# A change to a kernel

A Trainium2 kernel in raw Bass. Each change is traced through the code before it is run; then its result is given, and at the end why.

## The inputs

From the reference program:

~~~python
D_MODEL = 2048
BATCH = 1
SEQ = 256
DEPTH = 1
MEM_LEN = 256
MIX_W = D_MODEL
LRU_W = MIX_W // 4
LRU_BLOCKS = 4
LRU_CONV = 4
LRU_C = 8.0
ML_W = 3 * MIX_W // 8
ML_HEADS = 4
ML_DH = ML_W // ML_HEADS
ML_QKV_BLOCK = 4
ML_CONV = 4
ML_CHUNK = 128
MO_W = MIX_W - LRU_W - ML_W
MO_HEADS = 6
MO_DH = MO_W // MO_HEADS
MOBA_BLOCK = 256
MOBA_TOPK = 3
MOBA_Q_CHUNK = 16
XA_HEADS = 4
XA_DH = 128
XA_W = XA_HEADS * XA_DH
RMS_EPS = 1e-6
LN_EPS = 1e-5
NEG_INF = -1e30
SPLIT_SIZES = (LRU_W, LRU_W, ML_W, ML_W, ML_W, ML_HEADS, ML_HEADS, MO_W, MO_W, MO_W, MO_W)
IN_COLS = sum(SPLIT_SIZES)
SPLIT_POINTS = tuple(int(v) for v in np.cumsum(SPLIT_SIZES)[:-1])
DEPTH_2 = 2
GRID_W = 64
CTX_LEN = 256
N_MIXERS = 2
N_POOL_LAYERS = (DEPTH_2 + N_MIXERS - 1) // N_MIXERS
N_MLA_LAYERS = DEPTH_2 // N_MIXERS
POOL_WIDTH = D_MODEL
POOL_GROUPS = 4
POOL_GROUP_DIM = POOL_WIDTH // POOL_GROUPS
POOL_WINDOWS = (2, 4, 8, 16)
MLA_HEADS = 16
Q_LORA_RANK = 512
KV_LORA_RANK = 512
Q_BLOCK = 128
def setup_inputs(seed=0):
    out = dict(first_inputs(seed))
    for name, value in second_inputs(seed + 1).items():
        if name != "x":
            out[name + "_2"] = value
    return out
def setup_inputs(seed=0):
    import zlib
    import numpy as np
    out = dict(_drawn_inputs(seed))
    spreads = {}
    factors = {'mix_norm_g': 2.87,
     'lru_ba': 8.0,
     'lru_bx': 8.0,
     'ml_conv_b': 5.031,
     'ml_bi': 64.0,
     'ml_norm_g': 7.864,
     'xa_norm_g': 8.0,
     'mem_norm_g': 8.0,
     'ada_b_2': 3.274,
     'pool_b_grp_2': 8.0,
     'mla_q_norm_2': 3.429}
    for name, (base, spread) in spreads.items():
        noise = np.random.default_rng([zlib.crc32(name.encode()), seed]).standard_normal(out[name].shape)
        drawn = base * np.exp(spread * noise) if base else spread * noise
        out[name] = jnp.asarray(drawn.astype(out[name].dtype))
    for name, factor in factors.items():
        out[name] = (out[name] * factor).astype(out[name].dtype)
    return out
~~~

## The kernel

This version passes the check below. Parts that the changes do not touch are left out, as marked.

~~~python
from contextlib import ExitStack
import numpy as np
import concourse.bass as bass
from concourse import mybir
F32 = mybir.dt.float32
F32R = mybir.dt.float32r
ACT = mybir.ActivationFunctionType
ALU = mybir.AluOpType
AX = mybir.AxisListType
P = 128
T = 256
D = 2048
KD = D // P
GW = 512
KC = 4
# ... lines 16 to 18 left out
class Product:
    def __init__(self, name, w, chunks, groups, tiles, seqs, kind, k_groups=1, stride=GW, width=None, pack=None,
                 half=0, src="xs", dest=None, col0=0, korder=None, banks=8):
        self.name, self.w = name, w
        self.chunks = chunks
        self.groups = groups
        self.tiles = tiles
        self.seqs = seqs
        self.kind = kind
        self.stride = stride
        self.width = width or tiles * P
        self.pack = pack
        self.half = half
        self.src = src
        self.dest = dest
        self.col0 = col0
        self.korder = korder or list(range(chunks))
        self.banks = banks
        self.primed = 0
RINGS = {8: [0, 1, 2, 3, 5, 6, 7], 5: [0, 1, 2, 3, 7], 6: [0, 1, 2, 3, 6, 7], 4: [0, 1, 2, 3]}
def plan(steps):
    chunk = tile = turn = 0
    banks = 8
    count = {"dve": 0, "act": 0}
    last = {}
    for p in steps:
        p.chunk0, p.tile0 = chunk, tile
        p.freed = "act" if p.kind in ("copy1", "copy2", "grp", "gain1", "gain2") else "dve"
        p.free0 = count[p.freed]
        chunk += p.chunks * p.groups
        tile += (p.tiles - 1) * p.groups
        p.bank, p.bank_wait = {}, {}
        if p.banks != banks:
            turn, banks = 0, p.banks
        for i in range(p.groups):
            for n in range(p.tiles):
                if p.banks == 2:
                    bank = 2 * (i % 2) + n // 2
                    count[p.freed] += 1
                    p.bank[i, n], p.bank_wait[i, n] = bank, None if n % 2 else last.get(bank)
# ... lines 59 to 65 stand in the diff
                last[bank] = (p.freed, count[p.freed])
    return chunk
def vectors(a):
    v = lambda ap: ap.rearrange("(k p) -> k p", p=P)
    m = lambda ap: ap.rearrange("j (k p) -> (j k) p", p=P)
    return [
# ... lines 72 to 75 left out
        ("ada_b0", v(a["ada_b_2"][0]), 48), ("ada_b1", v(a["ada_b_2"][1]), 48),
# ... lines 77 to 94 left out
class Steps:
    def __init__(self, sem, order):
        self.sem, self.order, self.done = sem, {key: n + 1 for n, key in enumerate(order)}, 0
        self.chain = None
    def inc(self, ins, *key):
        self.done += 1
        assert self.order[key] == self.done, (key, self.order[key], self.done)
        ins.then_inc(self.sem, 1)
        if self.chain:
            self.chain.wait_ge(self.sem, self.done)
    def wait(self, eng, *key):
        eng.wait_ge(self.sem, self.order[key])
def build(nc, a, out):
# ... lines 108 to 110 left out
    mw_in, mw_out, mw_uq, mw_ukv = a["mla_w_in_2"][0], a["mla_w_out_2"][0], a["mla_w_uq_2"][0], a["mla_w_ukv_2"][0]
# ... lines 112 to 121 left out
    pgate = [Product(f"pgate{g}", pw_in, 4, 1, 4, 2, "gate2", dest=("y", 4 * g), col0=D + g * GW, banks=6) for g in range(4)]
    po = Product("po", pw_out, 4, 4, 4, 2, "gain2", src="mixed", dest=("y", 0), korder=[3, 2, 1, 0], banks=6)
    ckv = Product("ckv", mw_in, 4, 1, 4, 2, "copy2", dest=("y", 4), col0=GW, banks=6)
    kr = Product("kr", mw_in, 4, 1, 1, 2, "copy2", dest=("kr", 0), col0=2 * GW, width=64, pack="twice", banks=6)
    cq = Product("cq", mw_in, 4, 1, 4, 1, "copy1", dest=[32, 34, 36, 38], banks=6)
    GATES = [48 + 2 * k for k in range(8)] + [49 + 2 * k for k in range(8)]
    mg01 = Product("mg01", mw_in, 4, 2, 4, 1, "gate1", dest=GATES[0:8], col0=1088, banks=6)
    mg23 = Product("mg23", mw_in, 4, 2, 4, 1, "gate1", dest=GATES[8:16], col0=1088 + 2 * GW, banks=6)
    Q_SETS = [[44, 45, 46], [71, 72, 73]]
    KV_SETS = [[32, 34, 36, 38], [40, 67, 42, 69]]
# ... lines 132 to 138 stand in the diff
        products += [uq[j], ukv[j]]
    products += [mo]
    plan(products)
    ada = {win_a: 1, xo: 1, po: 2}
    ada.update({p: 1 for p in pu})
    ada.update({p: 2 for p in pg + pgate + uq + ukv})
    SPARSE = {kv: {(0, 2): 1, (0, 3): 1, (1, 0): 1, (1, 1): 1},
              win_c: {divmod(c, 4): n for c, n in ((3, 1), (7, 1), (8, 1), (9, 1), (10, 2), (11, 1), (12, 1), (15, 1),
# ... lines 147 to 159 left out
    with ctx:
        def sb(name, shape, dt=F32):
            return ctx.enter_context(nc.sbuf_tensor(name, shape, dt))
        def sem(name):
            return ctx.enter_context(nc.semaphore(name))
        all_steps = []
        def steps(name, order):
            st = Steps(sem(name), order)
            all_steps.append((name, st))
            return st
        BIG = sb("big", [P, NB, T])
        XS_AT = nc.sbuf_base
        XS = sb("operand", [P, KD, 2, 2 * T], F32R)
        PS_AT = nc.sbuf_base
        PS = sb("operand_small", [P, KC, 2, 2 * T], F32R)
        XSF = nc.alloc_sbuf_tensor_at("scratch", [P, KD, 2, 2 * T], F32, offset=XS_AT)
        PSF = nc.alloc_sbuf_tensor_at("scratch_small", [P, KC, 2, 2 * T], F32, offset=PS_AT)
        RAW = sb("raw", [P, 2, KC, GW])
        HI = sb("w_high", [P, 2, KC, GW], F32R)
        LO = sb("w_low", [P, 2, KC, GW], F32R)
        ARAW = sb("ada_raw", [P, 2, 2, GW])
        ACC = sb("ada_acc", [P, 2, GW])
        PICK = sb("row_picker", [P, 95])
# ... lines 183 to 185 left out
        for name, _, n in VEC:
# ... lines 187 to 192 left out
        MODS = sb("modulations", [P, 6, KD])
        SC = sb("silu_c", [P, 2, KD])
        ident = sb("ident", [P, P])
        ones = sb("ones", [P, P])
        RST = sb("rstd", [P, T])
        small = sb("small", [P, 64])
        EPS = small[:, 60:61]
        EPSLN = small[:, 61:62]
        EPSSQ = small[:, 62:63]
        PB = [ctx.enter_context(nc.psum_tensor(f"bank{i}", [P, 512], F32)) for i in range(8)]
        raw_ready = [[sem(f"raw_ready{n}{h}") for h in range(2)] for n in range(2)]
        hi_ready, lo_ready, chunk_done, tile_done = sem("hi_ready"), sem("lo_ready"), sem("chunk_done"), sem("tile_done")
        dve_freed, act_freed = sem("bank_freed_dve"), sem("bank_freed_act")
# ... lines 206 to 212 stand in the diff
        tok_in = [[sem(f"tok_in{q}{n}") for n in range(4)] for q in range(3)]
        tr_done, tr_free = sem("transposed"), sem("transpose_moved")
        hf_ready, xh_ready, xs_ready = sem("normed"), sem("operand_high"), sem("operand_ready")
        out_done, md = sem("out_done"), sem("modulation_step")
        tile = lambda t: BIG[:, t, :]
        def spare(n):
            return XSF[:, n // 2, n % 2, T:2 * T]
# ... lines 220 to 222 left out
        def sp_chunk(sp, p, i, j):
            c = p.chunk0 + p.chunks * i + j
            slot = c % 2
            cols = slice(p.col0 + p.stride * i, p.col0 + p.stride * i + p.width)
            for h in range(2):
                if c >= 2:
                    sp.wait_ge(lo_ready, 2 * (c - 2) + h + 1)
# ... lines 230 to 239 stand in the diff
        def packed(p):
            if p.pack == "heads":
                def nope(buf, raw):
                    if raw:
                        return buf[:, :, 0:384].rearrange("p k (a n) -> p k a n", a=2)[:, :, :, 0:P]
                    return buf[:, :, 0:2 * P].rearrange("p k (a n) -> p k a n", a=2)
# ... lines 246 to 253 left out
        def act_high(act, p, i, j):
            c = p.chunk0 + p.chunks * i + j
            slot = c % 2
            for h in range(2):
                act.wait_ge(raw_ready[slot][h], 16 * (c // 2 + 1))
                if c >= 2:
                    act.wait_ge(chunk_done, 2 * (c - 2) + h + 1)
# ... lines 261 to 264 left out
        def dve_low(dve, p, i, j):
            c = p.chunk0 + p.chunks * i + j
            slot = c % 2
            for h in range(2):
# ... lines 269 to 273 left out
                ins.then_inc(lo_ready, 1)
        def wait_tile(eng, p, i, n):
            if n < p.tiles - 1:
                eng.wait_ge(tile_done, p.tile0 + n + 1 + (p.tiles - 1) * i)
            else:
                eng.wait_ge(chunk_done, 2 * (p.chunk0 + p.chunks + p.chunks * i))
        def dest_ap(p, i, n):
            if isinstance(p.dest, list):
                if p.seqs == 1:
                    return tile(p.dest[p.tiles * i + n])
                return BIG[:, p.dest[n]:p.dest[n] + 2, :].rearrange("p a t -> p (a t)")
            if isinstance(p.dest, tuple):
                where, t0 = p.dest
                if where == "pool_u":
                    return UPAD[:, n]
                if where == "kr":
                    return KRT[:, :]
                base = YT0 + 2 * (t0 + n)
                if isinstance(i, int):
                    base += 2 * p.tiles * i
                    return BIG[:, base:base + 2, :].rearrange("p a t -> p (a t)")
                return BIG[:, bass.ds(base + 2 * p.tiles * i, 2), :].rearrange("p a t -> p (a t)")
            base = p.dest + n
            if isinstance(i, int):
                return BIG[:, base + p.tiles * i, :]
            return BIG[:, bass.ds(base + p.tiles * i, 1), :].rearrange("p a t -> p (a t)")
        def act_evac(act, p, i, only=None):
            for n in range(p.tiles) if only is None else [only]:
                if p.kind == "copy1":
                    wait_tile(act, p, i, n)
                    nc.scalar.activation(dest_ap(p, i, n), PB[p.bank[i, n]][:, 0:T], ACT.Copy).then_inc(act_freed, 1)
                elif p.kind == "copy2":
# ... lines 306 to 308 left out
                    if p.dest[0] == "pool_u":
                        if p.dest[1] < 3:
                            act.wait_ge(split_lo, splits[f"pp{p.dest[1] + 1}"] + n + 1)
                        src = src.rearrange("p (s t) -> p s t", s=2)
                        d = d[:, :, 8:8 + T]
                    nc.scalar.activation(d, src, ACT.Copy).then_inc(act_freed, 1)
                elif p.kind == "grp":
# ... lines 316 to 319 left out
                    nc.scalar.activation(dest_ap(p, i, n), PB[p.bank[i, n]][:, :], ACT.Identity,
                                         bias=PBS[:, k:k + 1], scale=V["pool_s"][:, k:k + 1]).then_inc(act_freed, 1)
                elif p.kind == "gain2":
                    wait_tile(act, p, i, n)
                    k, d, bank = 4 * i + n, dest_ap(p, i, n), PB[p.bank[i, n]]
                    if k == 0:
                        act.wait_ge(md, GATES0)
                    for q in range(2):
                        nc.scalar.activation(d[:, q * T:(q + 1) * T], bank[:, q * T:(q + 1) * T], ACT.Copy,
                                             scale=MODS[:, 4 + q, k:k + 1])
# ... lines 330 to 344 stand in the diff
                elif p.kind == "gate2":
                    wait_tile(act, p, i, n)
                    if p is pgate[2]:
                        act.wait_ge(split_lo, splits["pp0"] + 4)
                    elif p is not pgate[3]:
                        act.wait_ge(resid, p.steps0 - 4 + n + 1)
                    nc.scalar.activation(GT(p, n), PB[p.bank[i, n]][:, :], ACT.Sigmoid).then_inc(gate_ready, 1)
        def dve_evac(dve, p, i, only=None):
            for n in range(p.tiles) if only is None else [only]:
                d = dest_ap(p, i, n)
                if p.kind == "gate1":
                    dve.wait_ge(gate_ready, p.gate0 + p.tiles * i + n + 1)
                    nc.vector.tensor_tensor(d, d, PB[p.bank[i, n]][:, 0:T], ALU.mult).then_inc(dve_freed, 1)
                elif p.kind == "add1":
                    wait_tile(dve, p, i, n | 1 if p.banks == 2 else n)
                    nc.vector.tensor_tensor(d, own_half(p, PB[p.bank[i, n]], n), d, ALU.add).then_inc(dve_freed, 1)
                elif p.kind == "root1":
                    wait_tile(dve, p, i, n)
                    nc.vector.tensor_tensor(d, PB[p.bank[i, n]][:, 0:T], RST[:, :], ALU.mult).then_inc(dve_freed, 1)
                elif p.kind == "gate2":
                    dve.wait_ge(gate_ready, p.gate0 + n + 1)
                    nc.vector.tensor_tensor(GT(p, n), GT(p, n), PB[p.bank[i, n]][:, :], ALU.mult).then_inc(dve_freed, 1)
                    dve.wait_ge(dve_freed, p.free0 + n + 1)
                    nc.vector.tensor_tensor(d, GT(p, n), d, ALU.mult).then_inc(resid, 1)
        def dve_unit(dve, u):
            part, us = u % 8, u % 2
# ... lines 371 to 382 stand in the diff
                    ins.then_inc(ada_link, 1)
        def dve_ada(dve, p, i, j):
# ... lines 385 to 421 stand in the diff
        def own_half(p, bank, n):
            at = T * (n % 2) if p.banks == 2 else 0
            return bank[:, at:at + T]
        def pe_block(pe, p, i, j, n, k):
            slot = (p.chunk0 + p.chunks * i + j) % 2
            bank = PB[p.bank[i, n]]
            kk = p.korder[j] * KC + k
            hi, lo = HI[:, slot, k, n * P:(n + 1) * P], LO[:, slot, k, n * P:(n + 1) * P]
            first, last = j == 0 and k == 0, j == p.chunks - 1 and k == KC - 1
            if p.seqs == 1:
                x, out_ = (XS if p.src == "xs" else PS)[:, kk, :, p.half * T:(p.half + 1) * T], own_half(p, bank, n)
                first = first and not (p.banks == 2 and n % 2)
            elif p.src == "mixed":
                x, out_ = PS[:, kk - 12] if kk >= 12 else XS[:, kk], bank[:, :]
            else:
                x, out_ = (XS if p.src == "xs" else PS)[:, kk], bank[:, :]
            pe.matmul(out_, hi, x[:, 0, :], start=first, stop=False, skip_group_check=True)
# ... lines 439 to 446 stand in the diff
            c = p.chunk0 + p.chunks * i + j
            for h in range(2):
                pe.wait_ge(lo_ready, 2 * c + h + 1)
                for n in range(p.tiles):
                    if j == 0 and h == 0:
                        pe_bank(pe, p, i, n)
                    for k in (2 * h, 2 * h + 1):
                        ins = pe_block(pe, p, i, j, n, k)
                    if n == p.tiles - 1:
                        ins.then_inc(chunk_done, 1)
                    elif h == 1 and j == p.chunks - 1:
                        ins.then_inc(tile_done, 1)
            if slab is not None:
                pe_ada(pe, slab)
        def pe_half(pe, p, j, seq, tiles, last):
            c = p.chunk0 + j
            for h in range(2):
                pe.wait_ge(lo_ready, 2 * c + h + 1)
                for n in tiles:
                    if seq and h == 0:
                        pe_bank(pe, p, 0, n)
                    for k in (2 * h, 2 * h + 1):
                        slot, kk = c % 2, p.korder[j] * KC + k
# ... lines 470 to 474 left out
                if last and n == p.tiles - 1:
                    ins.then_inc(chunk_done, 1)
        def pe_tile(pe, p, n):
            if n == 0:
                pe.wait_ge(lo_ready, 2 * p.chunk0 + 1)
            pe_bank(pe, p, 0, n)
            for k in range(KC):
                if n == 0 and k == 2:
                    pe.wait_ge(lo_ready, 2 * p.chunk0 + 2)
                ins = pe_block(pe, p, 0, 0, n, k)
            if n == p.tiles - 1:
                ins.then_inc(chunk_done, 2)
            else:
                ins.then_inc(tile_done, 1)
# ... lines 489 to 540 left out
        TURNED_BANK = {0: [5, 6], 1: [5, 6], 2: [6]}
        def tok(q):
            return BIG[:, TOKT[q]:TOKT[q] + 16, :].rearrange("p (a k) t -> p a (k t)", a=2)
        def sp_turn(sp, q, src):
            for part in range(4):
                cols = slice(512 * part, 512 * (part + 1))
                sp.dma_start(tok(q)[:, :, cols], src[:, cols].rearrange("(a p) f -> p a f", p=P)).then_inc(tok_in[q][part], 16)
        def pe_turn(pe, q, kk):
            n, banks = 8 * q + kk, TURNED_BANK[q]
            pe.wait_ge(tok_in[q][kk // 2], 16)
            if n >= len(banks):
                pe.wait_ge(tr_free, n - len(banks) + 1)
# ... lines 553 to 556 left out
        def act_turn(act, q, kk):
            banks = TURNED_BANK[q]
            act.wait_ge(tr_done, 8 * q + kk + 1)
            d = BIG[:, XDEST[q] + 2 * kk:XDEST[q] + 2 * kk + 2, :].rearrange("p k t -> p (k t)")
            nc.scalar.activation(d, PB[banks[kk % len(banks)]][:, :], ACT.Copy).then_inc(tr_free, 1)
# ... lines 562 to 568 left out
        def act_norm_high(act, n, first=0, last=None):
            for k in range(first, n["nk"] if last is None else last):
                act.wait_ge(hf_ready, n["hf0"] + k + 1)
                if n["shift"] is None:
                    nc.scalar.activation(n["dst"](k, 0), hf_tile(n, k), ACT.Copy).then_inc(xh_ready, 1)
                else:
                    nc.scalar.activation(n["dst"](k, 0), hf_tile(n, k), ACT.Identity, bias=n["shift"](k)).then_inc(xh_ready, 1)
        def dve_operand(dve, n, first, last):
            def low(k):
# ... lines 578 to 581 left out
                else:
                    nc.vector.scalar_tensor_tensor(lo, hf, n["shift"](k), hi, ALU.add, ALU.subtract).then_inc(xs_ready, 1)
# ... lines 584 to 586 left out
                nc.vector.scalar_tensor_tensor(hf_tile(n, k), src_tiles(n, k), n["gain"](k), n["rst"],
                                               ALU.mult, ALU.mult).then_inc(hf_ready, 1)
# ... lines 589 to 614 left out
        sc_act, vec_turned = sem("silu_c_sigmoid"), sem("vectors_turned")
# ... lines 616 to 871 left out
        def act_lru_tap(act, b):
            lru_tap.inc(nc.scalar.activation(xc(b), tile(LX + b), ACT.Identity, bias=V["lru_conv_b"][:, b:b + 1],
                                             scale=V["lru_conv_w"][:, 12 + b:13 + b]), "c3", b)
# ... lines 875 to 880 left out
            lru_dve.inc(v.scalar_tensor_tensor(sp4, spz, 2.0, spt, ALU.mult, ALU.add), "sp")
# ... lines 882 to 957 left out
        def act_rates(act):
            s = nc.scalar.activation
            mg_dve.wait(act, "bm")
            mg_act.inc(s(rows(25).rearrange("p (c l) -> p c l", c=2), rB.rearrange("p (c l) -> p c l", c=2), ACT.Exp,
                         scale=-1.0), "em")
# ... lines 963 to 1051 left out
        def act_ml_tap(act, i):
            ml_tap.inc(nc.scalar.activation(UCT(i), tile(U + i), ACT.Identity, bias=V["ml_conv_b"][:, i:i + 1],
                                            scale=V["ml_conv_w"][:, 18 + i:19 + i]), "c3", i)
# ... lines 1055 to 1078 left out
        def pe_project(pe, i):
# ... lines 1080 to 1087 left out
            st.inc(pe.matmul(PB[6][:, T:T + P], UCT(i)[:, 0:P], BD(3 * i + 1), start=True, stop=True,
                             skip_group_check=True), "k", i)
# ... lines 1090 to 1104 left out
        CS_BANK = [5, 6, 7, 5]
# ... lines 1106 to 1116 left out
        def pe_states(pe, h):
            bank = PB[CS_BANK[h]]
# ... lines 1119 to 1121 left out
            for n, (t, r0, r1, off) in enumerate(segs(h)):
                w = WK(h)[:, off:off + r1 - r0]
                pe.matmul(bank[r0:r1, 256 * n:256 * n + DH], w, VTV[:, 0, DH * h:DH * (h + 1)], start=True, stop=True,
                          skip_group_check=True)
                ins = pe.matmul(bank[r0:r1, 256 * n + DH:256 * n + 193], w, ones[:, 0:1], start=True, stop=True,
                                skip_group_check=True)
# ... lines 1128 to 1494 left out
        def act_attn(act, A):
# ... lines 1496 to 1502 left out
            for h in range(A.heads):
# ... lines 1504 to 1507 left out
                for qt in range(2):
                    src = A.L(h)[:, qt, :] if A.biased else PB[5][:, qt * T:(qt + 1) * T]
                    A.act.inc(s(A.L(h)[:, qt, :], src, ACT.Exp, bias=m[:, qt:qt + 1], scale=scale_o,
                                accum_out=m[:, 2 + qt:3 + qt]), "e", h, qt)
# ... lines 1512 to 1559 left out
                dve_split(dve, "mo" if A.gates else "xo", h, tile(A.outs[h]), out_operand(A, h, 1), out_operand(A, h, 0))
# ... lines 1561 to 1574 left out
        def pe_moba(pe, c):
# ... lines 1576 to 1610 left out
            if c == 0:
                pe.wait_ge(act_freed, win_c.free0 + 24)
# ... lines 1613 to 1629 left out
        def act_moba(act, c):
# ... lines 1631 to 1635 left out
            def exponentials(h):
# ... lines 1637 to 1639 left out
                for qt in range(2):
                    mb_act.inc(s(ML(h)[:, qt, :], ML(h)[:, qt, :], ACT.Exp, bias=mb_stat(h)[:, qt:qt + 1], scale=scale_o,
                                 accum_out=mb_stat(h)[:, 2 + qt:3 + qt]), "e", h, qt)
# ... lines 1643 to 1665 left out
                    act_split(act, "mo", h, tile(MZ[h]), mo_operand(h, 0))
# ... lines 1667 to 1669 left out
                    act_split(act, "mo", h, tile(MZ[h]), mo_operand(h, 0))
        def dve_moba(dve, c):
# ... lines 1672 to 1702 left out
                output(4)
            else:
                for h in range(4):
                    dve_split(dve, "mo", h, tile(MZ[h]), mo_operand(h, 1), mo_operand(h, 0))
                output(5)
                for h in (4, 5):
# ... lines 1709 to 1715 stand in the diff
            four_cols = lambda ap: ap.rearrange("p (b n) -> p b n", n=4)
            for w in range(2):
                v.tensor_tensor(four_cols(MODS[:, 2 + w, :]), turned(turn)[:, w, 0:4, :], four_cols(V[f"ada_b{l}"][:, 0:16]), ALU.add).then_inc(md, 1)
                v.tensor_tensor(four_cols(MODS[:, w, :]), turned(turn)[:, w, 4:8, :], four_cols(V[f"ada_b{l}"][:, 16:32]), ALU.add).then_inc(md, 1)
                mdc[0] += 2
                dve.wait_ge(md, mdc[0])
                v.scalar_tensor_tensor(MODS[:, w, :], MODS[:, w, :], 1.0, V[f"pre{l}"], ALU.add, ALU.mult).then_inc(md, 1)
                mdc[0] += 1
        GFS = MODS[:, 4, :]
        def dve_final_gains(dve):
            v = nc.vector
            dve.wait_ge(md, mdc[0])
            v.tensor_tensor(MODS[:, 0, :], MODS[:, 0, :], V["final_g"], ALU.mult).then_inc(md, 1)
            v.tensor_tensor(GFS, V["final_g"], V["final_g"], ALU.mult).then_inc(md, 1)
            mdc[0] += 2
        def dve_gates(dve, l, turn):
            v = nc.vector
            dve.wait_ge(rows_turned, turn + 1)
            four_cols = lambda ap: ap.rearrange("p (b n) -> p b n", n=4)
            for w in range(2):
                v.tensor_tensor(four_cols(MODS[:, 4 + w, :]), turned(turn)[:, w, 8:12, :], four_cols(V[f"ada_b{l}"][:, 32:48]), ALU.add).then_inc(md, 1)
                mdc[0] += 1
                dve.wait_ge(md, mdc[0])
                v.tensor_tensor(MODS[:, 4 + w, :], MODS[:, 4 + w, :], V[f"post{l}"], ALU.mult).then_inc(md, 1)
                mdc[0] += 1
# ... lines 1741 to 1749 left out
        def pe_mixo(pe):
# ... lines 1751 to 1761 left out
            for c in range(8):
                i, j = divmod(c, 2)
                if c < 2:
                    pe.wait_ge(split_lo, splits["mo"] + (2, 6)[c])
# ... lines 1766 to 1782 left out
        def act_mixo(act):
            s = nc.scalar.activation
            def operand(i):
                for n in range(4):
                    k = 4 * i + n
                    act.wait_ge(dve_freed, mixo.free0 + k + 1)
# ... lines 1789 to 1792 left out
            act.wait_ge(split_lo, splits["mo"] + 6)
# ... lines 1794 to 1809 left out
            for j in range(4):
# ... lines 1811 to 1816 left out
                if j == 2:
                    act.wait_ge(chunk_done, 2 * (mixo.chunk0 + 8))
                    act_norm_high(act, norms["pre0c"], 0, 4)
                if j == 3:
                    act_norm_high(act, norms["pre0c"], 4, 8)
                    act.wait_ge(md, MODS0)
# ... lines 1823 to 1825 left out
        def dve_mixo(dve):
# ... lines 1827 to 1842 left out
            for j in range(4):
# ... lines 1844 to 1852 left out
                if j >= 2:
                    ctx_dve.wait(dve, "r")
                    dve.wait_ge(md, MODS0)
# ... lines 1856 to 1880 left out
        def act_xo(act):
            def squares(i):
                for n in range(4):
                    k = 4 * i + n
                    act.wait_ge(dve_freed, xo.free0 + k + 1)
# ... lines 1886 to 1916 left out
        PADW = T + 16
        UPAD = flat[:, 64 * T:64 * T + 4 * 2 * PADW].rearrange("p (n s t) -> p n s t", n=4, s=2)
# ... lines 1919 to 1921 left out
        PBS = small[:, 0:16]
# ... lines 1923 to 1934 left out
        def dve_pool(dve, g, n):
# ... lines 1936 to 1941 left out
            src, width = UPAD[:, n], PADW
# ... lines 1943 to 2266 left out
        def pe_latents(pe):
            xs = lambda n, k: pe.wait_ge(xs_ready, norms[n]["xs0"] + k)
            def sums(bank, src, c0=0):
                for k in range(4):
                    ins = pe.matmul(PB[bank][:, c0:c0 + T], ones[:, :], BIG[:, src + k, :], start=k == 0, stop=k == 3,
                                    skip_group_check=True)
# ... lines 2273 to 2296 left out
            for i in range(2):
                for j in range(4):
# ... lines 2299 to 2307 left out
                    if i == 1 and j == 1:
                        post_act.wait(pe, "rkv")
                        pe.wait_ge(rope_in, 48)
                        pe.wait_ge(act_freed, kr.free0 + 1)
# ... lines 2312 to 2316 left out
        rope_in = sem("rope_in")
# ... lines 2318 to 2343 left out
        wide = lambda t: BIG[:, t:t + 2, :].rearrange("p a t -> p (a t)")
        k_of = lambda j, h: wide(KV_SETS[j % 2][2 * h])
        v_of = lambda j, h: wide(KV_SETS[j % 2][2 * h + 1])
        before = lambda j, u, n: divmod(4 * j + u - n, 4)
        def pe_pairs(pe):
            def scores(a, u):
                h, qt = u // 2, u % 2
                bank, r = PB[5 + u % 2], slice(64 * h, 64 * h + 64)
# ... lines 2352 to 2374 left out
                for kt in range(4):
                    ins = pe.matmul(PB[4][:, 0:P], VA[u // 2][:, kt, :], PPT[u % 2][:, kt * P:(kt + 1) * P],
                                    start=kt == 0, stop=kt == 3)
                la_pe.inc(ins, "o", a, u)
            for j in range(10):
                products_on, a = j < 8, j - 1
# ... lines 2381 to 2391 stand in the diff
                    output(j - 2, 3)
                if att:
                    pe.wait_ge(act_freed, uq[a].free0 + 3)
                    pe.wait_ge(act_freed, ukv[a].free0 + 4)
                    if a:
                        la_act.wait(pe, "e", a - 1, 2)
# ... lines 2398 to 2497 left out
        def dve_pairs(dve):
# ... lines 2499 to 2515 left out
            for j in range(10):
                a = j - 1
                att, on = 0 <= a < 8, j < 8
                if j >= 2:
                    output(j - 2, 3)
                    la_act.wait(dve, "hi", j - 2)
                    st.inc(v.tensor_sub(XS[:, 2 * j - 4:2 * j - 2, 1, 0:T], OT, XS[:, 2 * j - 4:2 * j - 2, 0, 0:T].bitcast(F32)),
                           "lo", j - 2)
                if j == 9:
                    dve_low(dve, mo, 1, 0)
                if att:
# ... lines 2527 to 2533 stand in the diff
                if att:
                    maxima(a, 0)
                if 0 < j < 8:
                    dve_low(dve, ukv[j], 0, 0)
                if j == 8:
                    dve_low(dve, mo, 0, 1)
# ... lines 2540 to 2570 left out
        def sp_pairs(sp):
            sp_chunk(sp, uq[0], 0, 0)
            sp_chunk(sp, ukv[0], 0, 0)
            for j in range(8):
                sp_chunk(sp, uq[j + 1] if j < 7 else mo, 0, 0)
                sp_unit(sp, UNITS[uq[j].name, 0, 0][0])
                if j < 7:
                    sp_chunk(sp, ukv[j + 1], 0, 0)
                else:
                    sp_chunk(sp, mo, 0, 1)
                sp_unit(sp, UNITS[uq[j].name, 0, 0][1])
                sp_unit(sp, UNITS[ukv[j].name, 0, 0][0])
                sp_unit(sp, UNITS[ukv[j].name, 0, 0][1])
# ... lines 2584 to 2600 stand in the diff
                xt_act.wait(pe, "c", n - 1)
# ... lines 2602 to 2616 stand in the diff
                for j in range(4):
                    c = 4 * i + j
# ... lines 2619 to 2687 stand in the diff
        STAGES = ["front", "middle", "mixo", "cross", "xo", "latents",
                  "pairs", "mo"]
        def run(eng, me, stage_fn):
            for name in STAGES:
                stage_fn[name](eng)
                if name not in ("middle", "pairs", "mo"):
                    stage_end(eng, me)
        @block.sync
        def _(sp):
            sp_front(sp)
            sp_product(sp, win_c)
            for p in [mixa, mixo, xq, xo] + pool_chain + [cq, mg01, ckv, kr, mg23]:
                sp_product(sp, p)
            sp_pairs(sp)
            for c in range(2, 16):
                sp_chunk(sp, mo, *divmod(c, 4))
            sp_out(sp)
        @block.gpsimd
        def _(pool):
# ... lines 2707 to 2712 stand in the diff
                if name.endswith("_act"):
                    st.chain = act
            stages_ = dict(front=act_front, middle=act_middle, mixo=act_mixo,
                           cross=lambda e: act_attn(e, xa_att), xo=act_xo, latents=act_latents, pairs=act_pairs, mo=act_mo)
            run(act, "act", stages_)
        @block.vector
        def _(dve):
# ... lines 2720 to 2722 left out
            stages_ = dict(front=dve_front, middle=dve_middle,
                           mixo=dve_mixo, cross=lambda e: dve_attn(e, xa_att), xo=dve_xo, latents=dve_latents, pairs=dve_pairs,
                           mo=dve_mo)
            run(dve, "dve", stages_)
        @block.tensor
        def _(pe):
# ... lines 2729 to 2731 left out
def constants():
# ... lines 2733 to 2737 left out
    axis, part, f = (p % 64) // 32, (p % 32) // 16, p % 16
# ... lines 2739 to 2769 left out
~~~

## The check

Each version is built for the chip and then run in the instruction-level simulator with its race detector on. The run must end, and the outputs must be finite and agree with the reference within bounds. A version can fail by a data race, a semaphore race, a deadlock, NaN or inf, wrong values, a read of memory that it has not written, or a refusal by the build. The simulator fills memory that was never written with NaN and refuses most reads of bytes that still belong to an earlier tile. The race detector takes semaphore waits and drains, with what follows from them, as order. Queue order serves between TensorE's matmuls and transposes, except in the row-tile case below; on another engine it does not order a compute instruction's write after an earlier compute instruction's read, whatever the distance. It also counts as data races, when nothing orders them, two engines on one PSUM bank and 32-partition quadrant, reads included; two matmuls from different row tiles of one tiling mode into one bank and quadrant; and two Pool instructions in which different Q7 cores both read or both write the same 16 partitions, the cores being counted from each operand's start partition. A wait on an engine's compute instruction covers its earlier compute instructions. Most reads of SBUF or PSUM bytes last written under another tensor's name are refused, padding included.

## Change 1, to the kernel above

~~~diff
--- before.py
+++ after.py
@@ -59,7 +59,7 @@
                     if n % 2:
                         last[bank] = (p.freed, count[p.freed])
                     continue
-                bank = n if p.banks == 4 else RINGS[p.banks][turn % len(RINGS[p.banks])]
+                bank = 2 * (i % 2) + n if p.kind == "token" else n if p.banks == 4 else RINGS[p.banks][turn % len(RINGS[p.banks])]
                 turn += 1
                 count[p.freed] += 1
                 p.bank[i, n], p.bank_wait[i, n] = bank, last.get(bank)
@@ -132,7 +132,7 @@
     uq = [Product(f"uq{j}", mw_uq, 1, 1, 3, 1, "copy1", half=1, width=384, pack="heads", col0=384 * j, dest=Q_SETS[j % 2], banks=4)
           for j in range(8)]
     ukv = [Product(f"ukv{j}", mw_ukv, 1, 1, 4, 2, "copy2", src="ps", col0=GW * j, dest=KV_SETS[j % 2], banks=4) for j in range(8)]
-    mo = Product("mo", mw_out, 4, 4, 4, 1, "gain1", dest=32, banks=4)
+    mo = Product("mo", mw_out, 4, 4, 2, 1, "token", width=GW, banks=4)
     pool_chain = [pu[3], pu[2], pg[3], pu[1], pg[2], pu[0], pg[1], pgate[3], pg[0], pgate[2], pgate[1], pgate[0], po]
     products = [kv, win_a, win_b, win_c, mixa, mixo, xq, xo] + pool_chain + [cq, mg01, ckv, kr, mg23]
     for j in range(8):
@@ -206,7 +206,7 @@
         gate_ready, resid = sem("gate_ready"), sem("residual_step")
         ada_loaded = [sem("ada_loaded0"), sem("ada_loaded1")]
         ada_summed, rows_moved, rows_turned = sem("ada_summed"), sem("ada_rows_moved"), sem("ada_rows_turned")
-        rows_added = sem("ada_last_rows_added")
+        gate_rows_in = sem("gate_rows_in")
         ada_link = sem("ada_link")
         freed = {"dve": dve_freed, "act": act_freed}
         (ident_in, blocks_in, mask_in), vec_in = [sem(n + "_in") for n in ("ident", "blockmask", "mlmask")], [sem("vec_in_act"), sem("vec_in_pool")]
@@ -230,10 +230,12 @@
                 row = (p.korder[j] * KC + 2 * h) * P
                 src = p.w[row:row + 2 * P, cols].rearrange("(k p) n -> p k n", p=P)
                 sp.dma_start(RAW[:, slot, 2 * h:2 * h + 2, 0:p.width], src).then_inc(raw_ready[slot][h], 16)
+        def links(u):
+            return 4 * u if u <= 160 else 640 + 2 * (u - 160)
         def sp_unit(sp, u):
             part, us = u % 8, u % 2
             if u >= 2:
-                sp.wait_ge(ada_link, 4 * (u - 1))
+                sp.wait_ge(ada_link, links(u - 1))
             layer, m = divmod(u // 8, 12)
             src = a["ada_w_2"][layer, 2 * part * P:2 * (part + 1) * P, GW * m:GW * (m + 1)]
             sp.dma_start(ARAW[:, us], src.rearrange("(k p) n -> p k n", p=P)).then_inc(ada_loaded[us], 16)
@@ -330,15 +332,6 @@
                     if k >= 3:
                         po_dve.wait(act, "s", k - 2)
                     nc.scalar.activation(ACC2 if k == 0 else SQ2[k % 2], bank[:, :], ACT.Square).then_inc(act_freed, 1)
-                elif p.kind == "gain1":
-                    wait_tile(act, p, i, n)
-                    k, bank = 4 * i + n, PB[p.bank[i, n]]
-                    if k == 0:
-                        act.wait_ge(md, GATES1)
-                    nc.scalar.activation(dest_ap(p, i, n), bank[:, 0:T], ACT.Copy, scale=MODS[:, 4, k:k + 1])
-                    if k >= 5:
-                        mo_dve.wait(act, "s", k - 4)
-                    nc.scalar.activation(ACC1 if k == 0 else SQ1[k % 4], bank[:, 0:T], ACT.Square).then_inc(act_freed, 1)
                 elif p.kind == "gate1":
                     wait_tile(act, p, i, n)
                     nc.scalar.activation(dest_ap(p, i, n), PB[p.bank[i, n]][:, 0:T], ACT.Sigmoid).then_inc(gate_ready, 1)
@@ -371,12 +364,13 @@
             dve.wait_ge(ada_loaded[us], 16 * (u // 2 + 1))
             if part == 0 and u >= 8:
                 dve.wait_ge(ada_summed, u // 8)
+            sides = 2 if u < 160 else 1
             for k in range(2):
-                for v in range(2):
+                for v in range(sides):
                     if part == 0 and k == 0:
                         ins = nc.vector.tensor_scalar(ACC[:, v], ARAW[:, us, k], SC[:, v, 0:1], None, ALU.mult)
                     else:
-                        dve.wait_ge(ada_link, 4 * u + 2 * k + v - 1)
+                        dve.wait_ge(ada_link, links(u) + sides * k + v + 1 - sides)
                         ins = nc.vector.scalar_tensor_tensor(ACC[:, v], ARAW[:, us, k],
                                                              SC[:, v, 2 * part + k:2 * part + k + 1], ACC[:, v],
                                                              ALU.mult, ALU.add)
@@ -385,37 +379,45 @@
             for u in UNITS[p.name, i, j]:
                 dve_unit(dve, u)
         def pe_ada(pe, b):
-            pe.wait_ge(ada_link, 32 * (b + 1))
+            pe.wait_ge(ada_link, links(8 * (b + 1)))
             if b in (8, 13):
                 pe.wait_ge(rows_moved, 1 if b == 8 else 2)
             layer, m = divmod(b, 12)
-            for v in range(2):
-                r = 24 * layer + 12 * v + m
-                if b < 20:
+            if b >= 20:
+                ins = pe.matmul(PB[3][:, :], ones[:, :], ACC[:, 0, :], start=True, stop=True)
+            else:
+                for v in range(2):
+                    r = 24 * layer + 12 * v + m
                     ins = pe.matmul(PB[4][0:48, :], PICK[:, 47 - r:95 - r], ACC[:, v, :], start=b == 0 and v == 0,
                                     stop=b == 19 and v == 1, skip_group_check=True)
-                else:
-                    ins = pe.matmul(PB[3][0:48, :], PICK[:, 47 - r:95 - r], ACC[:, v, :], start=v == 0, stop=v == 1)
             ins.then_inc(ada_summed, 1)
-        ROWS = [BIG[0:48, t:t + 2, :].rearrange("p a t -> p (a t)") for t in (40, 74, 69, 74)]
-        TURN_BANK = {0: 6, 1: 5, 2: 7, 3: 5}
+        ROWS = [BIG[0:48, t:t + 2, :].rearrange("p a t -> p (a t)") for t in (40, 74, 69)]
+        TURN_BANK = {0: 6, 1: 5, 2: 7}
         def turned(turn):
             return PB[TURN_BANK[turn]][:, 0:192].rearrange("p (n l v m) -> p l v m n", n=4, l=2, v=2)[:, turn // 2]
         def act_rows(act, turn, slabs):
             act.wait_ge(ada_summed, slabs)
             nc.scalar.activation(ROWS[turn], PB[4][0:48, :], ACT.Copy).then_inc(rows_moved, 1)
-        def dve_last_rows(dve, q):
+        halves = lambda ap: ap.rearrange("p (s t) -> p s t", s=2)
+        GATE = [XSF[:, 4 + q, :, T:2 * T] for q in range(4)]
+        GATE_BIAS = [XSF[:, 8 + q, :, T:2 * T] for q in range(4)]
+        GATE_GAIN = [XSF[:, 12 + q, :, T:2 * T] for q in range(4)]
+        gate_dve = steps("gate_rows_dve", [(x, q) for q in range(4) for x in ("b", "g")])
+        def pool_gate_rows(pool):
+            pool.wait_ge(chunk_done, 2 * (mg23.chunk0 + mg23.chunks * mg23.groups))
+            for q in range(4):
+                bias = a["ada_b_2"][1:2, 2 * D + GW * q:2 * D + GW * (q + 1)]
+                gain = a["post_norm_2"][1:2, GW * q:GW * (q + 1)]
+                pool.dma_start(GATE_BIAS[q], halves(bias).to_broadcast([P, 2, T])).then_inc(gate_rows_in, 16)
+                pool.dma_start(GATE_GAIN[q], halves(gain).to_broadcast([P, 2, T])).then_inc(gate_rows_in, 16)
+        def dve_last_gates(dve, q):
             dve.wait_ge(ada_summed, 21 + q)
-            if q:
-                dve.wait_ge(rows_added, q)
-                nc.vector.tensor_tensor(ROWS[3], PB[3][0:48, :], ROWS[3], ALU.add).then_inc(rows_added, 1)
-            else:
-                nc.vector.tensor_copy(ROWS[3], PB[3][0:48, :]).then_inc(rows_added, 1)
+            if q == 0:
+                dve.wait_ge(gate_rows_in, 16 * 8)
+            gate_dve.inc(nc.vector.tensor_tensor(GATE[q], halves(PB[3][:, :]), GATE_BIAS[q], ALU.add), "b", q)
+            gate_dve.inc(nc.vector.tensor_tensor(GATE[q], GATE[q], GATE_GAIN[q], ALU.mult), "g", q)
         def pe_rows(pe, turn):
-            if turn < 3:
-                pe.wait_ge(rows_moved, turn + 1)
-            else:
-                pe.wait_ge(rows_added, 4)
+            pe.wait_ge(rows_moved, turn + 1)
             for n in range(4):
                 ins = pe.transpose(PB[TURN_BANK[turn]][:, 48 * n:48 * n + 48], ROWS[turn][:, n * P:(n + 1) * P], ident[0:48, 0:48])
             ins.then_inc(rows_turned, 1)
@@ -439,8 +441,6 @@
             pe.matmul(out_, hi, x[:, 1, :], start=False, stop=False, skip_group_check=True)
             return pe.matmul(out_, lo, x[:, 0, :], start=False, stop=last, skip_group_check=True)
         def pe_bank(pe, p, i, n):
-            if p is mo and (i, n) == (0, 3):
-                pe.wait_ge(rows_added, 4)
             if p.bank_wait[i, n]:
                 pe.wait_ge(freed[p.bank_wait[i, n][0]], p.bank_wait[i, n][1])
         def pe_chunk(pe, p, i, j, slab=None):
@@ -1709,7 +1709,7 @@
                     dve_split(dve, "mo", h, tile(MZ[h]), mo_operand(h, 1), mo_operand(h, 0))
         mdc = [0]
         quarter = four_of
-        MODS0, GATES0, MODS1, GATES1 = 8, 12, 18, 22
+        MODS0, GATES0, MODS1 = 8, 12, 18
         def dve_mods(dve, l, turn):
             v = nc.vector
             dve.wait_ge(rows_turned, turn + 1)
@@ -2381,11 +2381,11 @@
                 att = 0 <= a < 8
                 def beside_last(c):
                     if j == 8:
-                        pe_chunk(pe, mo, 0, c)
+                        pe_tokens(pe, 0, c)
                 def product(p, n):
                     if products_on:
                         if p is ukv and n == 3 and j and j % 2 == 0:
-                            pe.wait_ge(rows_added, j // 2)
+                            gate_dve.wait(pe, "b", j // 2 - 1)
                         pe_tile(pe, p[j], n)
                 product(uq, 0)
                 if j >= 2:
@@ -2527,7 +2527,7 @@
                     la_pe.wait(dve, "rot", a)
                     dve_rope(dve, tile(q_of(a)[2]), ("r1", "r2", "r3"), (a,))
                     if a % 2:
-                        dve_last_rows(dve, a // 2)
+                        dve_last_gates(dve, a // 2)
                 if on:
                     dve_evac(dve, uq[j], 0, 0)
                     dve_evac(dve, uq[j], 0, 1)
@@ -2584,17 +2584,47 @@
         out_ready = sem("out_ready")
         XT = BIG[:, 16:32, :].rearrange("p (a k) t -> p a (k t)", a=2)
         YT = BIG[:, 48:64, :].rearrange("p (a k) t -> p a (k t)", a=2)
-        ACC1, SQ1 = tile(68), [tile(64 + m) for m in range(4)]
+        piece = lambda n: (n // 2, n % 2, slice(GW * (n // 2), GW * (n // 2 + 1)))
+        UNUSED = wide(67)
+        SQS = small[:, 4:12].rearrange("p (i h) -> p h i", h=2)
         RT, SPARK = small[:, 0:2], small[:, 2:3]
-        piece = lambda n: (n // 2, n % 2, slice(512 * (n // 2), 512 * (n // 2 + 1)))
-        mo_dve = steps("mo_sums_dve", [("s", k) for k in range(1, 16)])
         xt_pe = steps("x_turned_pe", [("t", n) for n in range(8)])
         xt_act = steps("x_turned_act", [("c", n) for n in range(8)])
-        yt_pe = steps("y_turned_pe", [("t", n) for n in range(8)])
-        yt_act = steps("y_turned_act", [("c", n) for n in range(6)])
-        end_pe = steps("end_pe", [("r",)])
-        end_act = steps("end_act", [("spark",), ("r",)])
-        end_dve = steps("end_dve", [("r",)])
+        end_act = steps("end_act", [("q", i, h) for i in range(3) for h in range(2)] + [("spark",)]
+                        + [(x, *y) for h in range(2) for x, y in (("q", (3, h)), ("r", (h,)))])
+        end_dve = steps("end_dve", [(x, h) for h in range(2) for x in ("s", "r")])
+        def pe_tokens(pe, i, j):
+            c = mo.chunk0 + 4 * i + j
+            slot, end = c % 2, (i, j) == (3, 3)
+            def part(h, n):
+                if j == 0 and h == 0:
+                    pe_bank(pe, mo, i, n)
+                    if (i, n) == (1, 1):
+                        gate_dve.wait(pe, "b", 3)
+                bank = PB[mo.bank[i, n]][:, :]
+                for k in (2 * h, 2 * h + 1):
+                    x = XS[:, KC * j + k, :, n * P:(n + 1) * P]
+                    pe.matmul(bank, x[:, 0, :], HI[:, slot, k, :], start=j == 0 and k == 0, stop=False, skip_group_check=True)
+                    pe.matmul(bank, x[:, 0, :], LO[:, slot, k, :], start=False, stop=False, skip_group_check=True)
+                    ins = pe.matmul(bank, x[:, 1, :], HI[:, slot, k, :], start=False, stop=j == 3 and k == 3,
+                                    skip_group_check=True)
+                return ins
+            if end:
+                for n in range(2):
+                    for h in range(2):
+                        pe.wait_ge(lo_ready, 2 * c + h + 1)
+                        ins = part(h, n)
+                    if n:
+                        ins.then_inc(chunk_done, 2)
+                    else:
+                        ins.then_inc(tile_done, 1)
+                return
+            for h in range(2):
+                pe.wait_ge(lo_ready, 2 * c + h + 1)
+                ins = part(h, 0)
+                if h == 1 and j == 3:
+                    ins.then_inc(tile_done, 1)
+                part(h, 1).then_inc(chunk_done, 1)
         def pe_turn_x(pe, n):
             k4, h, _ = piece(n)
             if n:
@@ -2602,15 +2632,9 @@
             for m in range(4):
                 ins = pe.transpose(PB[4][:, m * P:(m + 1) * P], BIG[:, 4 * k4 + m, h * P:(h + 1) * P], ident[:, :])
             xt_pe.inc(ins, "t", n)
-        def pe_turn_y(pe, i):
-            pe.wait_ge(act_freed, mo.free0 + 4 * i + 4)
-            for n in (2 * i, 2 * i + 1):
-                k4, h, _ = piece(n)
-                if n >= 2:
-                    yt_act.wait(pe, "c", n - 2)
-                for m in range(4):
-                    ins = pe.transpose(PB[6 + h][:, m * P:(m + 1) * P], BIG[:, 32 + 4 * k4 + m, h * P:(h + 1) * P], ident[:, :])
-                yt_pe.inc(ins, "t", n)
+        def act_squares(act, i, h):
+            wait_tile(act, mo, i, h)
+            end_act.inc(nc.scalar.activation(UNUSED, PB[mo.bank[i, h]][:, :], ACT.Square, accum_out=SQS[:, h, i:i + 1]), "q", i, h)
         def act_mo(act):
             s = nc.scalar.activation
             for i in range(4):
@@ -2619,69 +2643,52 @@
                     if c >= 5:
                         act_high(act, mo, i, j)
                     if j == 0 and i:
-                        act_evac(act, mo, i - 1)
+                        for h in range(2):
+                            act_squares(act, i - 1, h)
                     if 6 <= c <= 13:
                         n = c - 6
                         xt_pe.wait(act, "t", n)
                         xt_act.inc(s(XT[:, n % 2, piece(n)[2]], PB[4][:, :], ACT.Copy), "c", n)
-                    if i and j == 3:
-                        for n in (2 * i - 2, 2 * i - 1):
-                            yt_pe.wait(act, "t", n)
-                            yt_act.inc(s(YT[:, n % 2, piece(n)[2]], PB[6 + n % 2][:, :], ACT.Copy), "c", n)
             end_act.inc(s(SPARK, EPS, ACT.Sqrt), "spark")
-            act_evac(act, mo, 3)
-            end_pe.wait(act, "r")
-            end_act.inc(s(RT, PB[5][:, 0:2], ACT.Sqrt, bias=EPS, scale=1.0 / D), "r")
+            for h in range(2):
+                act_squares(act, 3, h)
+                end_dve.wait(act, "s", h)
+                end_act.inc(s(RT[:, h:h + 1], RT[:, h:h + 1], ACT.Sqrt, bias=EPS, scale=1.0 / D), "r", h)
+        def dve_by_gates(dve, i, h):
+            end_act.wait(dve, "q", i, h)
+            cols = slice(GW * i, GW * (i + 1))
+            nc.vector.tensor_tensor(halves(YT[:, h, cols]), halves(PB[mo.bank[i, h]][:, :]), GATE[i], ALU.mult).then_inc(dve_freed, 1)
         def dve_mo(dve):
             v = nc.vector
-            def add(k):
-                dve.wait_ge(act_freed, mo.free0 + k + 1)
-                mo_dve.inc(v.tensor_tensor(ACC1, ACC1, SQ1[k % 4], ALU.add), "s", k)
             for i in range(4):
                 for j in range(4):
                     if 4 * i + j >= 5:
                         dve_low(dve, mo, i, j)
-                    if (i, j) == (0, 3):
-                        dve_gates(dve, 1, 3)
-                    if i and 4 * (i - 1) + j:
-                        add(4 * (i - 1) + j)
-            for k in range(12, 16):
-                add(k)
-            end_act.wait(dve, "r")
-            end_dve.inc(v.reciprocal(RT, RT), "r")
-            for n in range(8):
-                _, h, cols = piece(n)
-                if n < 6:
-                    yt_act.wait(dve, "c", n)
-                else:
-                    yt_pe.wait(dve, "t", n)
-                xt_act.wait(dve, "c", n)
-                y = YT[:, h, cols] if n < 6 else PB[6 + h][:, :]
-                v.scalar_tensor_tensor(XT[:, h, cols], y, RT[:, h:h + 1], XT[:, h, cols], ALU.mult, ALU.add).then_inc(out_ready, 1)
+                    if j == 0 and i:
+                        for h in range(2):
+                            dve_by_gates(dve, i - 1, h)
+            for h in range(2):
+                end_act.wait(dve, "q", 3, h)
+                end_dve.inc(v.tensor_reduce(RT[:, h:h + 1], SQS[:, h, :], AX.X, ALU.add), "s", h)
+                dve_by_gates(dve, 3, h)
+                end_act.wait(dve, "r", h)
+                end_dve.inc(v.reciprocal(RT[:, h:h + 1], RT[:, h:h + 1]), "r", h)
+                dve.wait_ge(dve_freed, mo.free0 + 7 + h)
+                for i in range(4):
+                    cols = slice(GW * i, GW * (i + 1))
+                    xt_act.wait(dve, "c", 2 * i + h)
+                    v.scalar_tensor_tensor(XT[:, h, cols], YT[:, h, cols], RT[:, h:h + 1], XT[:, h, cols],
+                                           ALU.mult, ALU.add).then_inc(out_ready, 1)
         def pe_mo(pe):
             la_act.wait(pe, "hi", 7)
             la_dve.wait(pe, "lo", 7)
-            for i in range(4):
-                for j in range(4):
-                    c = 4 * i + j
-                    if c >= 3:
-                        pe_chunk(pe, mo, i, j)
-                    if c == 3:
-                        pe_rows(pe, 3)
-                    if 4 <= c <= 11:
-                        pe_turn_x(pe, c - 4)
-                    if i and j == 1:
-                        pe_turn_y(pe, i - 1)
-            pe.wait_ge(md, GATES1)
-            pe_turn_y(pe, 3)
-            mo_dve.wait(pe, "s", 15)
-            for h in range(2):
-                ins = pe.matmul(PB[5][:, h:h + 1], ACC1[:, h * P:(h + 1) * P], ones[:, 0:1], start=True, stop=True,
-                                skip_group_check=True)
-            end_pe.inc(ins, "r")
+            for c in range(3, 16):
+                pe_tokens(pe, *divmod(c, 4))
+                if 4 <= c <= 11:
+                    pe_turn_x(pe, c - 4)
         def sp_out(sp):
             for n in range(8):
-                k4, h, cols = piece(n)
+                h, cols = n // 4, slice(GW * (n % 4), GW * (n % 4 + 1))
                 sp.wait_ge(out_ready, n + 1)
                 sp.dma_start(out[0, h * P:(h + 1) * P, cols], XT[:, h, cols]).then_inc(out_done, 16)
             sp.wait_ge(out_done, 16 * 8)
@@ -2707,6 +2714,7 @@
             load_vectors(pool, 1)
             pool.dma_start(gb[0:4, 0:1], a["ml_bi"].rearrange("l h -> h l")).then_inc(gb_in, 16)
             pool.dma_start(gb[0:4, 1:2], a["ml_bf"].rearrange("l h -> h l")).then_inc(gb_in, 16)
+            pool_gate_rows(pool)
         @block.scalar
         def _(act):
             for name, st in all_steps:
~~~

### Trace

1. The hunks in the diff's order.
 - `plan`: for kind "token", bank `2*(i%2)+n`.
 - `mo`: 2 tiles, width 512, no dest.
 - Semaphores: `rows_added` out, `gate_rows_in` in.
 - `links(u)` and `sp_unit`: new `ada_link` targets.
 - `act_evac`: the gain1 branch goes.
 - `dve_unit`: one side from unit 160.
 - `pe_ada`: slabs 20 to 23 become an all-ones matmul over the whole of bank 3; `ROWS[3]` goes.
 - `pool_gate_rows`, `dve_last_gates`: rows in XSF slots 4 to 15, upper halves.
 - `pe_bank`, `product`, `dve_pairs`: waits and calls renamed.
 - `pe_tokens`, `act_squares`, `dve_by_gates`, `act_mo`, `dve_mo`, `pe_mo`, `sp_out`: the tail rewritten in token layout.
 - The Pool block calls `pool_gate_rows`.

2. Banks of `mo`. Groups 0 and 2 take banks 0 and 1; groups 1 and 3 take 2 and 3. `freed` is "dve", since "token" is not in the act tuple. Group 0 waits on `ukv[7]` evacuations of banks 0 and 1, and group 1 on those of banks 2 and 3. Group 2 waits `dve_freed` at free0+1 and +2, and group 3 at +3 and +4. `dve_by_gates` increments in the order (0,0), (0,1), (1,0), (1,1), so these name the right reads. One `tile_done` per group matches `(p.tiles - 1) * p.groups` = 4.

3. `ada_link`. At u=160 `links` gives 640; at 168, 656; at 192, 704. A one-sided unit makes two increments. For u=161, k=0 the wait is 642+0+0+1-1 = 642, all earlier operations. For k=1 it is 643. With two sides the expression becomes 4u+2k+v-1, as before. `sp_unit` at u=162 waits links(161)=642, that is, unit 160 finished with the slot. `pe_ada(20)` waits 656. The counts close.

4. Is side 0 the one needed? The removed gain used `MODS[:, 4]`, which is w=0 of `turned`, and r was `24*layer+12*v+m` with v=0. Slab 20 is layer 1, m=8, column 4096 = 2*D, matching the bias slice `2 * D + GW * q`. `ones.T @ ACC[:,0,:]` puts the column sum on all 128 partitions. Only one TensorE write port and 512 fp32 columns are involved: one bank, as the Trainium skill's PSUM page allows.

5. Bank 3 in the pairs stage. Does `ukv` tile 3 overwrite an unread gate row? At j=2 `gate_dve.wait(pe, "b", 0)` stands before it; j=4 and 6 wait b1 and b2. Row 3 is read at a=7, j=8; `mo` (1,1), the first `mo` write of bank 3, waits "b", 3. Group 0 no longer touches bank 3, so dropping the (0,3) wait loses nothing. The lines placing `pe_ada` within `pe_pairs` are left out and unchanged; the evacuation being ordered against already covered an ACT read of all partitions.

6. Gate rows: who owns XSF slots 4 to 15, upper half? `ckv` and `kr` read full 2T rows; both come before `mg23` in the product list. The Pool waits `2 * (mg23.chunk0 + 8)` on `chunk_done`, so those reads are over, and with them the operand writes that PE had waited for. `uq` has half=1 and korder [0], hence reads slots 0 to 3 only. `mo` operands are `XS[..., 0:T]`, the lower half. Bias and gain are written as XSF by DMA over [P,2,256] and read as XSF; GATE is written by DVE as XSF before its read. Names agree. Other scratch uses of these halves inside the pairs stage are on left-out lines.

7. Arrival. Eight DMAs add 16 each, and DVE waits 128 before row 0, the full total, so sharing one semaphore is harmless. The Pool's call is its last work, so it delays nothing after it.

8. DVE read after write in `dve_last_gates`: "g" reads GATE just written by "b". The Trainium skill's VectorE page says the drain does not make this safe. `Steps.inc` waits when `chain` is set; the removed `mo_dve` accumulated ACC1 in place with no other wait, which fixes that names ending in `_dve` are chained. `gate_rows_dve` ends so. Each operation has one PSUM input.

9. `pe_tokens` by hand.
 - (0,0): start at k=0, h=0 for banks 0 and 1; each bank gets hi·hi, hi·lo, lo·hi over 16 k-blocks; stop at j=3, k=3.
 - Stationary `XS[:, 4j+k, :, n*P:(n+1)*P]` is 128×128, moving HI is 128×512.
 - `chunk_done` rises by one per h; at (3,3) by 2 on n=1 and `tile_done` by 1 on n=0.
 - Thus `wait_tile` for (3,1), 2*(chunk0+16), is met exactly.
 - Chunk 3 needs slots 12 to 15, pairs 6 and 7, and `pe_mo` waits both hi and lo of 7.

10. Can the tail deadlock? ACT at c=8 issues `act_high` 8, then squares of group 1, needing chunk 7; DVE's low 7 precedes its own c=8 work. PE's `pe_turn_x(3)` waits copy 2, which ACT makes after those squares; chunk 7 precedes that transpose on PE. At c=12 the same holds with chunk 11 and copy 6. Group 3's bank waits at chunk 12 are met by DVE at c=8. No cycle.

11. Bank collision between the ACT square and the DVE multiply: both read one bank, and the PSUM page counts read against read. `end_act.wait(dve, "q", i, h)` orders them; PE returns to that bank only after `dve_freed`, hence after both.

12. Finish. `end_act` order is q30, r0, q31, r1 after spark; ACT issues exactly that. `end_dve` is s0, r0, s1, r1; DVE likewise. s0 waits q30; r waits s; the reciprocal waits r. `dve_freed` free0+7+h covers `YT` through (3,h), and copy index 2i+h is block i of half h. `out_ready` counts h-major, as `sp_out` now reads. `SQS[:, h, i]` is column 4+2i+h; all four are written before the reduce. Each square is over the ungated bank, as before.

13. `UNUSED` is tiles 67 and 68, formerly V of `ukv[7]` and then SQ1/ACC1 space. ACT writes it after chunk 3, which PE ran after pair 7's hi and lo, hence after PE's earlier V reads. Successive writes are chained. `YT` tiles 48 to 63 held gates, whose last pair ends with lo 7, before the first `dve_by_gates`. `small` columns 4 to 12 are likewise written after that point.

14. Weighing: every counted semaphore agrees, and no fault is followed to failure. The riskiest new access is the Pool DMA into upper halves 8 to 15, together with GATE in 4 to 7; the `chunk_done` wait for `mg23` and the slot 0 to 3 limit of `uq` close it against the printed users. What remains open is left-out scratch use. The forecast is a pass.

Verdict before the run: it passes the check (chance of passing: 77 in 100).

### Result

The version passed the check. It also gave the right result on a Trainium2 chip.

## Why change 1 passed

A near version failed with a data race:

~~~text
PsumBankConflict: PSUM bank conflict (core 0): Activation READ(bank0) and the earlier DVE READ(bank0) both use PSUM bank 0, partitions 0-31, and nothing orders them: the earlier instruction is DVE instruction #2133 and engine Activation is only synchronized with DVE instructions through #2130.
Prior Instruction I-9240 : DVE TensorTensor wait:S[tile_done]>=190 out=[dt.float32@big_set+12288:[[19968, 128], [1, 512]]] in=[dt.float32@bank0_set:[[512, 128], [1, 512]], dt.float32@scratch_49_set+4352:[[16384, 128], [512, 2], [1, 256]]] op=AluOpType.mult  update:S[bank_freed_dve]++1
[cut]
~~~

From that version to this one:

~~~diff
--- before.py
+++ after.py
@@ -2600,6 +2600,4 @@
                 if j == 0 and h == 0:
                     pe_bank(pe, mo, i, n)
-                    if i >= 2:
-                        end_act.wait(pe, "q", i - 2, n)
                     if (i, n) == (1, 1):
                         gate_dve.wait(pe, "b", 3)
@@ -2658,5 +2656,5 @@
                 end_act.inc(s(RT[:, h:h + 1], RT[:, h:h + 1], ACT.Sqrt, bias=EPS, scale=1.0 / D), "r", h)
         def dve_by_gates(dve, i, h):
-            wait_tile(dve, mo, i, h)
+            end_act.wait(dve, "q", i, h)
             cols = slice(GW * i, GW * (i + 1))
             nc.vector.tensor_tensor(halves(YT[:, h, cols]), halves(PB[mo.bank[i, h]][:, :]), GATE[i], ALU.mult).then_inc(dve_freed, 1)
@@ -2671,7 +2669,7 @@
                             dve_by_gates(dve, i - 1, h)
             for h in range(2):
-                dve_by_gates(dve, 3, h)
                 end_act.wait(dve, "q", 3, h)
                 end_dve.inc(v.tensor_reduce(RT[:, h:h + 1], SQS[:, h, :], AX.X, ALU.add), "s", h)
+                dve_by_gates(dve, 3, h)
                 end_act.wait(dve, "r", h)
                 end_dve.inc(v.reciprocal(RT[:, h:h + 1], RT[:, h:h + 1]), "r", h)
~~~

The riskiest place is the pair of readers of each `mo` bank. ACT squares it in `act_squares` and DVE multiplies it in `dve_by_gates`, and the check counts two engines reading one bank and quadrant as a race. The line that holds it is `end_act.wait(dve, "q", i, h)`: DVE reads only after ACT's square of that bank is complete.

PE's return is covered through the same chain. `mo` is freed on "dve", so groups 2 and 3 wait on `dve_freed`, and each such increment follows the square.

The near version had `wait_tile(dve, mo, i, h)` there, and its message shows the DVE TensorTensor waiting only on `tile_done` 190, multiplying bank0 by scratch. ACT's read of bank0 was ordered with DVE only through #2130, not #2133. Its extra PE wait, `end_act.wait(pe, "q", i - 2, n)`, kept PE off the bank but did not order the two readers.

Moving `dve_by_gates(dve, 3, h)` below the `tensor_reduce` changes when the multiply issues and also puts it behind `end_act.wait(dve, "q", 3, h)`; the wait inside the function names the same square. The rule is in the check's text, and the PSUM skill page states it too, reads against reads included.

The trace in hindsight. The forecast was right. Step 11 decided it: it named the read against read on one bank and the wait that orders it.

Step 8 has a false sentence, "Each operation has one PSUM input": the "b" add reads `PB[3]`, but the "g" multiply reads only `GATE[q]` and `GATE_GAIN[q]`, with no PSUM input. Two slips are smaller. Step 1 counts `pe_bank` among the waits renamed, but the diff drops its (0,3) wait, as step 5 says. Step 13's "columns 4 to 12" are 4 to 11, since the slice is `small[:, 4:12]`.

Step 8's chaining on DVE was inferred: the printed line shows it only for names ending in `_act`. Steps 5 and 6 left the `pe_ada` placement and other scratch uses on left-out lines. The pass settles these in the simulator, and the chip gave the right result.

To carry over. When a change gives one PSUM bank and 32-partition quadrant two reading engines, check that one reader waits on the other's completion, directly or through a chain of waits, not only that both wait on the matmul and that PE waits for both.
